# A change to a kernel

A Trainium2 kernel in Tile. Each change is traced through the code before it is run; then its result is given, and at the end why.

## The inputs

From the reference program:

~~~python
D_MODEL = 1024
BATCH = 1
SEQ = 512
DEPTH = 2
GRID_W = 64
CTX_LEN = 256
CHUNK = 128
A_GROUPS = 4
A_W = D_MODEL // 2
A_GROUP_DIM = A_W // A_GROUPS
B_HEAD_DIM = 64
B_W = D_MODEL // 2
B_HEADS = B_W // B_HEAD_DIM
WIN_H = 8
WIN_W = 16
MIX_IN = 2 * A_W + 3 * B_W
MIX_OUT = A_W + B_W
CONV_K = 31
CONV_W = D_MODEL
FFN = 4 * D_MODEL
N_EVEN = (DEPTH + 1) // 2
N_ODD = DEPTH // 2
EPS = 1e-6
NEG = -1e30
kernel_name = "hybrid_gmlp_natten_conformer_dit"
_drawn_inputs = setup_inputs
def setup_inputs(seed: int = 0) -> dict:
    key = jax.random.key(seed)
    ks = jax.random.split(key, 24)
    f32 = jnp.float32
    nrm = lambda k, shape, s: jax.random.normal(k, shape, f32) * s
    D = D_MODEL
    return {
        "x": nrm(ks[0], (BATCH, SEQ, D), 1.0),
        "c": nrm(ks[1], (BATCH, D), 1.0),
        "ctx": nrm(ks[2], (BATCH, CTX_LEN, D), 1.0),
        "c_ctx": nrm(ks[3], (D,), 1.0),
        "w_mod": nrm(ks[4], (DEPTH, D, 6 * D), 0.5 * D ** -0.5),
        "b_mod": nrm(ks[5], (DEPTH, 6 * D), 0.02),
        "norm_g": 1.0 + nrm(ks[6], (DEPTH, 2, D), 0.05),
        "w_in": nrm(ks[7], (N_EVEN, D, MIX_IN), D ** -0.5),
        "w_out": nrm(ks[8], (N_EVEN, MIX_OUT, D), MIX_OUT ** -0.5),
        "ln_v_g": 1.0 + nrm(ks[9], (N_EVEN, A_W), 0.05),
        "w_sp": nrm(ks[10], (N_EVEN, A_GROUPS, CHUNK, CHUNK), CHUNK ** -0.5),
        "b_sp": 1.0 + nrm(ks[11], (N_EVEN, A_GROUPS, CHUNK), 0.1),
        "rpb": nrm(ks[12], (N_EVEN, B_HEADS, 2 * WIN_H - 1, 2 * WIN_W - 1), 0.1),
        "w_pw1": nrm(ks[13], (N_ODD, D, 2 * CONV_W), D ** -0.5),
        "b_pw1": nrm(ks[14], (N_ODD, 2 * CONV_W), 0.02),
        "w_dw": nrm(ks[15], (N_ODD, CONV_K, CONV_W), CONV_K ** -0.5),
        "b_dw": nrm(ks[16], (N_ODD, CONV_W), 0.02),
        "ln_c_g": 1.0 + nrm(ks[17], (N_ODD, CONV_W), 0.05),
        "ln_c_b": nrm(ks[18], (N_ODD, CONV_W), 0.02),
        "w_pw2": nrm(ks[19], (N_ODD, CONV_W, D), CONV_W ** -0.5),
        "b_pw2": nrm(ks[20], (N_ODD, D), 0.02),
        "w_ff1": nrm(ks[21], (DEPTH, D, FFN), D ** -0.5),
        "w_ff2": nrm(ks[22], (DEPTH, FFN, D), FFN ** -0.5),
        "final_g": 1.0 + nrm(ks[23], (D,), 0.05),
    }
def setup_inputs(seed=0):
    import zlib
    import numpy as np
    out = dict(_drawn_inputs(seed))
    spreads = {}
    factors = {'ctx': 129.424,
     'ln_v_g': 7.194,
     'b_sp': 3.472,
     'rpb': 52.464,
     'b_pw1': 8.0,
     'b_dw': 8.0,
     'ln_c_g': 6.062,
     'ln_c_b': 28.23,
     'b_pw2': 8.0,
     'c_ctx': 8.0}
    for name, (base, spread) in spreads.items():
        noise = np.random.default_rng([zlib.crc32(name.encode()), seed]).standard_normal(out[name].shape)
        drawn = base * np.exp(spread * noise) if base else spread * noise
        out[name] = __import__('jax').numpy.asarray(drawn.astype(out[name].dtype))
    for name, factor in factors.items():
        out[name] = (out[name] * factor).astype(out[name].dtype)
    return out
~~~

## The kernel

This version passes the check below. Parts that the changes do not touch are left out, as marked.

~~~python
import math
from collections import deque
from contextlib import ExitStack
import numpy as np
import concourse.bass as bass
import concourse.tile as tile
from concourse import mybir
from concourse._compat import with_exitstack
F32 = mybir.dt.float32
F32R = mybir.dt.float32r
AF = mybir.ActivationFunctionType
ALU = mybir.AluOpType
AX = mybir.AxisListType
P = 128
D = 1024
KC = D // P
T = 512
TC = 256
H = T // 2
EPS = 1e-6
NEG = -1e30
CONV_K = 31
PAD = CONV_K // 2
VECTOR_CONV = (1, 2, 3)
V_BMOD = 0
V_NG = V_BMOD + 96
V_FG = V_NG + 32
V_LNV = V_FG + 8
V_BPW1 = V_LNV + 4
V_WDW = V_BPW1 + 16
V_BDW = V_WDW + 8 * CONV_K
V_LCG = V_BDW + 8
V_LCB = V_LCG + 8
V_BPW2 = V_LCB + 8
NV = V_BPW2 + 8
C_ID = 0
C_ANTI = C_ID + P
C_HEAD = C_ANTI + P
C_TAP = C_HEAD + 2
C_MASK = C_TAP + 32
NC_ = C_MASK + 3 * 256
KSTART = [0, 8, 24, 32]
KKIND = [0, 1, 1, 2]
SHIFT = [0, -8, -8, -16]
@with_exitstack
def body(ctx: ExitStack, tc: tile.TileContext, I: dict, out: bass.AP):
# ... lines 47 to 49 left out
    cp = ctx.enter_context(tc.tile_pool(name="consts", bufs=1))
    wp = ctx.enter_context(tc.tile_pool(name="weights", bufs=1))
    bp = ctx.enter_context(tc.tile_pool(name="blocks", bufs=1))
    pp = ctx.enter_context(tc.tile_pool(name="psum", bufs=8, space=bass.MemoryType.PSUM))
    uid = [0]
    def nm(s):
        uid[0] += 1
        return f"{s}_{uid[0]}"
    def bank():
        return pp.tile([P, 512], F32, tag="ps", name=nm("ps"))
    def blk(dt=F32, s="b"):
        return bp.tile([P, 512], dt, tag="blk", name=nm(s), bufs=18)
    def slot(dt=F32, cols=512, s="t"):
        return bp.tile([P, cols], dt, tag="tmp", name=nm(s), bufs=6)
    def small(cols=8, s="sm"):
        return bp.tile([P, cols], F32, tag="small", name=nm(s), bufs=24)
    FULL = [(0, T)]
    HALVES = [(0, H), (H, T)]
    def mm3(ps, w, a, first, last):
        pe.matmul(ps, w[0], a[0], start=first, stop=False)
        pe.matmul(ps, w[1], a[0], start=False, stop=False)
        pe.matmul(ps, w[0], a[1], start=False, stop=last)
    def split(hi, lo, src, e=None, el=None):
        (e or act.copy)(hi, src)
        (el or dve).tensor_tensor(lo, src, hi.bitcast(F32), op=ALU.subtract)
    class Pieces:
        def __init__(self, parts):
            self.parts = parts
        def __getitem__(self, at):
            _, k, c = at
            return self.parts[k // 2][:, k % 2, c]
    class Weights:
        def __init__(self, srcs):
            self.srcs = srcs
            self.raws, self.his, self.extra = {}, {}, {}
            self.loaded = self.cut = self.used = self.freed = 0
        def load(self):
            n = self.loaded
            if n >= len(self.srcs):
                return
            self.loaded += 1
            t = wp.tile([P, KC, 256], F32, tag="raw", name=nm("raw"), bufs=2)
            sync.dma_start(t, self.srcs[n].rearrange("p (k c) -> p k c", c=256))
            self.raws[n] = t
        def piece(self, i, q, el=None):
            if q == 0:
                if i in self.extra:
                    parts = self.extra[i]()
                else:
                    hl = [wp.tile([P, KC, 256], F32R, tag=t, name=nm(t), bufs=2) for t in ("whi", "wlo")]
                    parts = [[t[:, 2 * j : 2 * j + 2, :] for j in range(4)] for t in hl]
                self.his[i] = tuple(Pieces(t) for t in parts)
            hi, lo = self.his[i]
            e = (dve, pool)[q % 2] if el == "both" else el
            split(hi.parts[q], lo.parts[q], self.raws[i][:, 2 * q : 2 * q + 2, :], el=e)
            self.cut += 1
            if q == 3:
                del self.raws[i]
                self.load()
        def pieces(self, n=1, el=None):
            for _ in range(n):
                i, q = divmod(self.cut, 4)
                held = sum(t not in self.extra for t in range(self.freed, i))
                if i >= self.loaded or (held > 1 and i not in self.extra):
                    return
                self.piece(i, q, el)
        def use(self):
            i = self.used
            self.used += 1
            while self.cut < 4 * (i + 1):
                before = self.cut
                self.pieces()
                assert self.cut > before
            return self.his.pop(i)
        def free(self):
            self.freed += 1
    ff_srcs = []
    for l in range(2):
        s = [I["w_ff1"][l, i] for i in range(4)]
        for g in range(1, 4):
            f1 = [I["w_ff1"][l, 4 * g + i] for i in range(4)]
            f2 = [I["w_ff2"][l, g - 1, i] for i in range(4)]
            s += [f1[0]] + (f2 + f1[1:] if g < 3 else f2[:3] + f1[1:] + f2[3:])
        ff_srcs.append(s + [I["w_ff2"][l, 3, i] for i in range(4)])
    w_in = I["w_in"]
    W = Weights([w_in[i] for i in (4, 5, 8, 9, 6, 7, 2, 3, 0, 1)] + [I["w_out"][i] for i in range(4)]
                + ff_srcs[0] + [I["w_pw1"][i] for i in range(8)] + [I["w_pw2"][i] for i in range(4)]
                + ff_srcs[1])
    aux = deque()
    def work(us):
        while aux and us > 0:
            queue = aux[0]
            cost, go = queue.popleft()
            go()
            us -= cost
            if not queue:
                aux.popleft()
            elif len(aux) > 1:
                aux[0], aux[1] = aux[1], aux[0]
    def steps(m, w, c, acts, evac, t0=0, t1=T, ks=range(KC), every=2):
        ks = list(ks)
        ps = bank()[:, : t1 - t0]
        for n, k in enumerate(ks):
            mm3(ps, (w[0][:, k, c : c + P], w[1][:, k, c : c + P]),
                (acts[k][0][:, t0:t1], acts[k][1][:, t0:t1]), n == 0, n == len(ks) - 1)
            if n % every == every - 1 and n < len(ks) - 1:
                yield
        evac(m, ps, t0, t1)
        yield
    def run(gen):
        for _ in gen:
            pass
    def together(ms, acts, evac, t0=0, t1=T, ks=range(KC), hook=None):
        ks = list(ks)
        pss = [bank()[:, : t1 - t0] for _ in ms]
        for n, k in enumerate(ks):
            a = acts[k][0][:, t0:t1], acts[k][1][:, t0:t1]
            for (m, w, c), ps in zip(ms, pss):
                pe.matmul(ps, w[0][:, k, c : c + P], a[0], start=n == 0, stop=False)
                pe.matmul(ps, w[1][:, k, c : c + P], a[0], start=False, stop=False)
            for (m, w, c), ps in zip(ms, pss):
                pe.matmul(ps, w[0][:, k, c : c + P], a[1], start=False, stop=n == len(ks) - 1)
            if hook:
                hook(n)
        return [lambda m=m, ps=ps: evac(m, ps, t0, t1) for (m, w, c), ps in zip(ms, pss)]
    def chunk(m, w, c, acts, evac, us, ks=range(KC), t0=0, t1=T, np_=2, el=None):
        ks = list(ks)
        ps = bank()[:, : t1 - t0]
        for n, k in enumerate(ks):
            mm3(ps, (w[0][:, k, c : c + P], w[1][:, k, c : c + P]),
                (acts[k][0][:, t0:t1], acts[k][1][:, t0:t1]), n == 0, n == len(ks) - 1)
        W.pieces(np_, el)
        work(us)
        evac(m, ps, t0, t1)
    ma = ExitStack()
    mpa = ma.enter_context(tc.tile_pool(name="mixer_a", bufs=1))
    def aslot(dt=F32, s="a"):
        return mpa.tile([P, 512], dt, tag="ablk", name=nm(s), bufs=12)
    cc = slot(cols=KC * 32, s="cc").rearrange("p (k m) -> p k m", m=32)
    sync.dma_start(cc, I["cc"])
    x0 = []
    for k in range(KC):
        t = aslot(s="x0")
        x0.append(t)
        sync.dma_start(t, I["xT"][:, k, :])
    st = ExitStack()
    sp = st.enter_context(tc.tile_pool(name="start", bufs=1))
    wmA = []
    def graw():
        return wp.tile([P, 2048], F32, tag="graw", name=nm("graw"), bufs=1)
    def load_wmA(i):
        w = graw() if i == 0 else sp.tile([P, 2048], F32, name=f"wmA{i}")
        sync.dma_start(w, I["wmA"][i])
        wmA.append(w.rearrange("p (k n) -> p k n", k=2))
    vec = cp.tile([P, NV], F32, name="vec")
    sync.dma_start(vec, I["vec"])
    kon = cp.tile([P, NC_], F32, name="kon")
    sync.dma_start(kon[:, :C_MASK], I["kon"][:, :C_MASK])
    for i in range(4):
        load_wmA(i)
    W.load()
    W.load()
    for i in range(4, 8):
        load_wmA(i)
    ctile = []
    for k in range(0, KC, 2):
        t = aslot(s="ctx")
        sync.dma_start(t.rearrange("p (a b) -> p a b", b=TC), I["ctxT"][:, k : k + 2, :])
        ctile += [t[:, :TC], t[:, TC:]]
    sync.dma_start(kon[:, C_MASK:], I["kon"][:, C_MASK:])
    ident = kon[:, C_ID : C_ID + P]
    anti = kon[:, C_ANTI : C_ANTI + P]
    ones = cp.tile([P, P], F32, name="ones")
    pool.memset(ones, 1.0)
    epsc = cp.tile([P, 1], F32, name="epsc")
    pool.memset(epsc, EPS)
    expo = cp.tile([P, 2], F32, name="expo")
    pool.memset(expo, -0.5)
    eps4 = cp.tile([P, 1], F32, name="eps4")
    pool.memset(eps4, 4 * EPS)
    def vcol(base, i, n=1):
        return vec[:, base + i : base + i + n]
    def preload(func):
        act.activation(small(1, "pre"), epsc, func)
    mods = {}
    class SumSq:
        def __init__(self, e=None):
            self.acc = self.late = None
            self.e = e or dve
        def add(self, src, t0, t1):
            if self.acc is None:
                self.acc = blk(s="acc")
                self.done = 0
            if self.done < t1:
                assert self.done == t0
                self.done = t1
                act.activation(self.acc[:, t0:t1], src, AF.Square)
                return
            sq = slot(cols=t1 - t0, s="sq")
            act.activation(sq, src, AF.Square)
            self.flush()
            self.late = sq, t0, t1
        def flush(self):
            if self.late:
                sq, t0, t1 = self.late
                self.e.tensor_tensor(self.acc[:, t0:t1], self.acc[:, t0:t1], sq, op=ALU.add)
                self.late = None
        def total(self, t0, t1):
            self.flush()
            self.ps = bank()[:, : t1 - t0]
            pe.matmul(self.ps, ones, self.acc[:, t0:t1], start=True, stop=True)
        def rstd(self, t0, t1):
            r = slot(cols=t1 - t0, s="rstd")
            act.activation(r, self.ps, AF.Sqrt, bias=epsc, scale=1.0 / D)
            dve.reciprocal(r, r)
            return r
    def gain(norm, s):
        t = small(8, "gs")
        dve.scalar_tensor_tensor(t, s, 1.0, vcol(V_NG, norm * 8, 8), op0=ALU.add, op1=ALU.mult)
        return t
    def modulate(items, r, alt):
        low = None
        for k, (src, gs, sh, hi, lo) in enumerate(items):
            t = slot(cols=src.shape[-1], s="t")
            dve.scalar_tensor_tensor(t, src, gs, r, op0=ALU.mult, op1=ALU.mult)
            if alt(k):
                act.activation(t, t, AF.Identity, bias=sh)
                act.copy(hi, t)
            else:
                act.activation(hi, t, AF.Identity, bias=sh)
            if low:
                low()
            def low(t=t, sh=sh, hi=hi, lo=lo, k=k):
                if alt(k):
                    pool.tensor_tensor(lo, t, hi.bitcast(F32), op=ALU.subtract)
                else:
                    dve.scalar_tensor_tensor(lo, t, sh, hi.bitcast(F32), op0=ALU.add, op1=ALU.subtract)
            yield
        low()
        yield
    def pair(s="h"):
        return blk(F32R, s + "hi"), blk(F32R, s + "lo")
    sc = blk(s="sc")[:, : KC * 32].rearrange("p (k m) -> p k m", m=32)
    act.activation(sc, cc, AF.Silu)
# ... lines 294 to 300 left out
    def mod_products(f, k0, k1):
        if k0 == 0:
            pmod[f] = bank()[:, :256]
        for k in range(k0, k1):
            for g in range(4):
                pe.matmul(pmod[f][32 * g : 32 * g + 32, :], sc[:, k, :],
                          wmA[4 * f + k // 2][:, k % 2, g * 256 : (g + 1) * 256],
                          start=k == 0, stop=k == KC - 1)
    def mod_columns(f):
        pm = pmod[f]
        ms = slot(cols=256, s="ms")
        act.copy(ms, pm)
        pmt = bank()[:, :256]
        for j in range(2):
            pe.transpose(pmt[:, j * P : (j + 1) * P], ms[:, j * P : (j + 1) * P], ident)
        m = cp.tile([P, 2, 2, 4], F32, name=f"modA{f}")
        gs = cp.tile([P, 2, 4], F32, name=f"gsA{f}")
# ... lines 318 to 326 left out
    def colA(v, k):
        f, j = divmod(k, 4)
        return gsA[f][:, v, j : j + 1], modA[f][:, v, 0, j : j + 1]
    h = [pair() for _ in range(KC)]
    q0 = [bank() for _ in range(4)]
    def first_products(k0, k1):
        for k in range(k0, k1):
            for n in range(4):
                w, c = wqk[n // 2], (n % 2) * P
                mm3(q0[n], (w[0][:, k, c : c + P], w[1][:, k, c : c + P]), h[k], k == 0, k == KC - 1)
    def first_operand(f):
        return modulate([(x0[k], *colA(0, k), h[k][0], h[k][1]) for k in range(4 * f, 4 * f + 4)], r0,
                        lambda k: False)
    cB = cp.tile([P, D], F32, name="cB")
    for i in range(2):
        pb = bank()
        for k in range(4):
            dgc = slot(cols=P, s="dgc")
            pool.tensor_scalar(dgc, ident, sc[:, 4 * i + k, 0:1], None, op0=ALU.mult)
            pe.matmul(pb[:, k * P : (k + 1) * P], ones, dgc, start=True, stop=True)
        act.copy(cB[:, i * 512 : (i + 1) * 512], pb)
    mod_products(0, 0, 8)
    mod_columns(0)
# ... lines 350 to 358 left out
    W.piece(1, 2)
    run(mod)
    W.piece(0, 3, pool)
    W.piece(1, 3)
# ... lines 363 to 371 left out
    for k in range(KC):
        cs.add(ctile[k], 0, TC)
    run(first_operand(1))
    st.close()
    first_products(4, 5)
# ... lines 377 to 380 left out
    for l, q in gemv_srcs:
        mods[(l, q)] = cp.tile([P, 8], F32, name=f"mod{l}{q}")
    gemv_tile = {}
    gpool = [None, 1]
    gs_ = ExitStack()
    def gemv_load(i):
        if i < 40:
            if gpool[0] and i % 2:
                t = gpool[0].tile([P, 2048], F32, tag="graw2", name=nm("graw2"), bufs=1)
            else:
                t = graw()
            sync.dma_start(t, I["wmB"][i])
            gemv_tile[i] = t
    def gemv(j):
        i, e = divmod(j, 2)
        l, q = gemv_srcs[j // 8]
        wv = gemv_tile[i][:, e * D : (e + 1) * D]
        dve.tensor_tensor_reduce(
            out=wv, in0=wv, in1=cB, scale=1.0, scalar=vcol(V_BMOD, l * 48 + q * 8 + j % 8),
            op0=ALU.mult, op1=ALU.add, accum_out=mods[(l, q)][:, j % 8 : j % 8 + 1])
        if e:
            del gemv_tile[i]
            while gpool[1] < (i + 3 if gpool[0] else i + 2):
                gemv_load(gpool[1])
                gpool[1] += 1
    def queue_gemv(j0, j1):
        jobs = [(1.2, lambda j=j: gemv(j)) for j in range(j0, j1)]
        if aux:
            aux[0].extend(jobs)
        else:
            aux.append(deque(jobs))
    mix = ExitStack()
    mp = mix.enter_context(tc.tile_pool(name="mixer", bufs=1))
    def mslot(dt=F32, s="m"):
        return mp.tile([P, 512], dt, tag="mblk", name=nm(s), bufs=14)
    def perm(t):
        return t.rearrange("p (b r c) -> p r b c", b=8, r=8)
    def tok(t):
        return t.rearrange("p (r b c) -> p r b c", b=8, r=8)
# ... lines 420 to 435 left out
    def first_v():
        ts = [mp.tile([P, 512], F32R, tag="s", name=nm("w3"), bufs=4) for _ in range(4)]
        lo = wp.tile([P, 2048], F32R, tag="graw", name=nm("w3"), bufs=1)
        return [[t.rearrange("p (k c) -> p k c", c=256) for t in
                 (ts if e == 0 else [lo[:, 512 * q : 512 * q + 512] for q in range(4)])] for e in range(2)]
# ... lines 441 to 450 left out
    def ctx_k(p_, w, c):
        ps = bank()[:, :TC]
        for k in range(KC):
            mm3(ps, (w[0][:, k, c : c + P], w[1][:, k, c : c + P]), hc[k], k == 0, k == KC - 1)
            if k == 3:
                yield
        t = mslot(F32R, "kc")
        act.copy(t[:, :TC], ps)
        dve.tensor_tensor(t[:, TC:], ps, t[:, :TC].bitcast(F32), op=ALU.subtract)
        kc_s[p_] = (t[:, :TC], t[:, TC:])
        yield
    def turn_v(m, t):
        v = mp.tile([P, 7, P], F32, tag="vtok", name=nm("vtok"), bufs=2)
        pa, pb = bank(), bank()
        for i in range(4):
            pe.transpose(pa[:, i * P : (i + 1) * P], t[:, i * P : (i + 1) * P], ident)
        for i in range(3):
            pe.transpose(pb[:, i * P : (i + 1) * P], t[:, i * P + 64 : (i + 1) * P + 64], ident)
        act.copy(v[:, 0:4, :].rearrange("p a b -> p (a b)"), pa)
        act.copy(v[:, 4:7, :].rearrange("p a b -> p (a b)"), pb[:, : 3 * P])
        v_s[m] = v
    later = deque()
    def evac_v(m, ps, t0, t1):
        t = aslot(s="vt")
        act.copy(perm(t), tok(ps))
        later.append(lambda: turn_v(m, t))
    def do_later():
        while later:
            later.popleft()()
    vc = [mp.tile([P, 512], F32, tag="vc", name=f"vc{i}", bufs=2) for i in range(2)]
    def ctx_v(i, w, n):
        ps = bank()[:, :256]
        for k in range(KC):
            hh, hl = hc[k][0][:, n * P : (n + 1) * P], hc[k][1][:, n * P : (n + 1) * P]
            pe.matmul(ps, hh, w[0][:, k, :], start=k == 0, stop=False)
            pe.matmul(ps, hl, w[0][:, k, :], start=False, stop=False)
            pe.matmul(ps, hh, w[1][:, k, :], start=False, stop=k == KC - 1)
            if k == 3:
                yield
        act.copy(vc[n][:, i * 256 : (i + 1) * 256], ps)
        yield
    def values(i):
        w = W.use()
        for e in range(2):
            yield from steps(2 * i + e, w, e * P, h, evac_v)
        yield from ctx_v(i, w, 0)
        yield from ctx_v(i, w, 1)
        W.free()
        if i == 0:
            do_later()
    def project(p_):
        w = W.use()
        yield from steps(("q", p_), w, 0, h, evac_qk)
        yield from steps(("k", p_), w, P, h, evac_qk)
        yield from ctx_k(p_, w, P)
        W.free()
    biases = mp.tile([P, 13, 256], F32, name="biases")
    pool.memset(biases[:, 12, :], 0.0)
    def load_bias(hd):
        rev = mp.tile([P, 272], F32, tag="rev", name=nm("rev"), bufs=2)
        src = I["rpb"]
        for b in range(2):
            sync.dma_start(
                rev[64 * b : 64 * b + 64, :265],
                bass.AP(src.tensor, src.offset + hd * 465 + 8 * b, [[31, 8], [1, 8], [1, 265]]))
        return rev
    def head_bias(hd, rev):
        ps = bank()
        pe.matmul(ps[:, :265], anti, rev[:, :265], start=True, stop=True)
        bt = biases[:, 3 * (hd % 4) : 3 * (hd % 4) + 3, :]
        for kind, sh in enumerate((0, -8, -16)):
# ... lines 522 to 530 left out
    gmv = mp.tile([P, 4, 4, 2], F32, name="gmv")
    gn, u_s = {}, {}
    def gelu2(dst, ps, n):
        t = slot(cols=n, s="gelu")
        act.activation(t, ps, AF.Square, scale=math.sqrt(0.044715))
        dve.scalar_tensor_tensor(t, t, 1.0, ps, op0=ALU.add, op1=ALU.mult)
        act.activation(t, t, AF.Tanh, scale=math.sqrt(2.0 / math.pi))
        dve.scalar_tensor_tensor(dst, t, 1.0, ps, op0=ALU.add, op1=ALU.mult)
    def gate(i):
        w = W.use()
        for n in range(4):
            ps = bank()[:, :256]
            for k in range(KC):
                hh, hl = h[k][0][:, n * P : (n + 1) * P], h[k][1][:, n * P : (n + 1) * P]
                pe.matmul(ps, hh, w[0][:, k, :], start=k == 0, stop=False)
                pe.matmul(ps, hl, w[0][:, k, :], start=False, stop=False)
                pe.matmul(ps, hh, w[1][:, k, :], start=False, stop=k == KC - 1)
                if k == 3:
                    yield
            if i == 0:
                gn[n] = mslot(s="gn")
            gt = gn[n][:, i * 256 : (i + 1) * 256]
            gelu2(gt, ps, 256)
            for e in range(2):
                bs = small(6, "bs")
                dve.bn_stats(bs, gt[:, e * P : (e + 1) * P])
                dve.bn_aggr(gmv[:, n, 2 * i + e, :], bs)
            yield
        W.free()
    def gate_norm():
        sd = mp.tile([P, 16], F32, name="gsd")
        act.activation(sd, gmv[:, :, :, 1].rearrange("p a b -> p (a b)"), AF.Sqrt, bias=eps4)
        dve.reciprocal(sd, sd)
        for n in range(4):
            for g in range(4):
                dve.tensor_scalar(gn[n][:, g * P : (g + 1) * P], gn[n][:, g * P : (g + 1) * P],
                                  gmv[:, n, g, 0:1], sd[:, 4 * n + g : 4 * n + g + 1],
                                  op0=ALU.subtract, op1=ALU.mult)
    def evac_u(m, ps, t0, t1):
        u_s[m] = mslot(s="u")
        gelu2(u_s[m], ps, T)
    def content(i):
        w = W.use()
        for e in range(2):
            yield from steps(2 * i + e, w, e * P, h, evac_u)
        W.free()
    units = [(p_, j) for p_ in range(4) for j in range(4)]
    sm, pts, po, yb, tot = {}, {}, {}, {}, {}
    def scores(u):
        p_, j = units[u]
        b0 = KSTART[j] // 8
        if j == 0:
            tot[p_] = mp.tile([P, 8], F32, tag="tot", name=nm("tot"), bufs=2)
        kk = tuple(k_s[p_][i][:, b0 * 64 : b0 * 64 + 256] for i in range(2))
        pss = []
        for e in range(2):
            hd = 2 * p_ + e
            ps = bank()
            qh = tuple(q_s[hd][i][:, j * P : (j + 1) * P] for i in range(2))
            mm3(ps[:, :256], qh, kk, True, True)
            mm3(ps[:, 256:], qh, kc_s[p_], True, True)
            pss.append(ps)
        res = []
        for e in range(2):
            hd = 2 * p_ + e
            s = mp.tile([P, 512], F32, tag="s", name=nm("s"), bufs=4)
# ... lines 597 to 605 left out
    def turn(u):
# ... lines 607 to 610 left out
        for e in range(2):
# ... lines 612 to 615 left out
            t = mp.tile([P, 512], F32, tag="pt", name=nm("pt"), bufs=2)
            (dve.tensor_copy if e else act.copy)(t, pt)
            pts[u].append(t)
        del sm[u]
    def weigh(u):
# ... lines 621 to 623 left out
        b0 = KSTART[j] // 8
        i0 = b0 // 2 if b0 % 2 == 0 else 4 + b0 // 2
        for i in range(4):
            for e in range(2):
                hd = 2 * p_ + e
                lv = v_s[p_][:, i0 + i, e * 64 : e * 64 + 64] if i < 2 else vc[i - 2][:, hd * 64 : hd * 64 + 64]
                pe.matmul(po[p_][e * 64 : e * 64 + 64, j * P : (j + 1) * P], lv,
                          pts[u][e][:, i * P : (i + 1) * P], start=i == 0, stop=i == 3)
        del pts[u]
        if j == 3:
            pr = bank()
            for i in range(4):
                for e in range(2):
                    pe.matmul(pr[64 * e : 64 * e + 64, i * P : (i + 1) * P],
                              tot[p_][:, 4 * e + i : 4 * e + i + 1].to_broadcast([P, 64]), ident,
                              start=True, stop=True)
            rs = slot(s="rs")
            act.copy(rs, pr)
            b = aslot(s="yb")
            dve.tensor_tensor(tok(b), perm(po[p_]), perm(rs), op=ALU.mult)
            yb[p_] = b
    revs = {hd: load_bias(hd) for hd in range(2)}
    run(ctx_k(0, wqk[0], P))
    W.free()
    run(ctx_k(1, wqk[1], P))
    W.free()
    for n, _ in enumerate(values(0)):
# ... lines 651 to 656 left out
    def filling():
        yield from values(1)
        yield from project(2)
        yield from project(3)
        for name, s in (("bsp", I["b_sp"].partition_broadcast(P)), ("wsp", I["w_spT"])):
            gate_in[name] = mslot(s=name).rearrange("p (g q) -> p g q", q=P)
            sync.dma_start(gate_in[name], s)
        yield from gate(0)
        yield from gate(1)
        yield from content(0)
        yield from content(1)
    fill = filling()
    nfill = [0]
    def more(n):
        for _ in range(n):
            if next(fill, 1) is None:
                nfill[0] += 1
            W.pieces(1)
    NU = len(units)
    for u in range(NU):
# ... lines 677 to 682 left out
        if u >= 1:
            turn(u - 1)
        if p_ < 3 and j in (0, 1):
            revs[2 * p_ + 2 + j] = load_bias(2 * p_ + 2 + j)
        if p_ < 3 and j in (1, 2):
            head_bias(2 * p_ + 1 + j, revs.pop(2 * p_ + 1 + j))
        more(1)
        work(2 if u < 12 else 0)
        if u in (7, 11):
            later.popleft()()
        if u >= 8:
            more(1)
    weigh(NU - 2)
    turn(NU - 1)
    more(2)
    weigh(NU - 1)
    gate_norm()
    more(100)
    y = {}
    for p_ in range(4):
        y[4 + p_] = pair(s="y")
        split(y[4 + p_][0], y[4 + p_][1], yb[p_])
    for g in range(4):
        ps = bank()
        for n in range(4):
            pe.matmul(ps[:, n * P : (n + 1) * P], gn[n][:, g * P : (g + 1) * P], gate_in["wsp"][:, g, :],
                      start=True, stop=True)
        s = slot(s="sg")
        dve.scalar_tensor_tensor(
            s.rearrange("p (n q) -> p n q", q=P), ps.rearrange("p (n q) -> p n q", q=P),
            vcol(V_LNV, g), gate_in["bsp"][:, g : g + 1, :].to_broadcast([P, 4, P]), op0=ALU.mult, op1=ALU.add)
        dve.scalar_tensor_tensor(s, s, 0.5, u_s[g], op0=ALU.mult, op1=ALU.mult)
        y[g] = pair(s="y")
        split(y[g][0], y[g][1], s)
    mix.close()
    ma.close()
    xp = ctx.enter_context(tc.tile_pool(name="stream", bufs=1))
    x = xp.tile([P, KC, T], F32, name="x")
    for i in range(2):
        sync.dma_start(x[:, 4 * i : 4 * i + 4, :], I["xT"][:, 4 * i : 4 * i + 4, :])
    def residual(gate, ss):
        def evac(m, ps, t0, t1):
            dve.scalar_tensor_tensor(x[:, m, t0:t1], ps, gate[:, m : m + 1], x[:, m, t0:t1],
                                     op0=ALU.mult, op1=ALU.add)
            if ss is not None:
                ss.add(x[:, m, t0:t1], t0, t1)
        return evac
    def norm_between(acts, evac, ss, norm, l, qs, qc, evac_next, ids, third, ks=range(KC),
                     between=lambda: None):
        (a0, a1), (b0, b1) = HALVES
        hs = [pair() for _ in range(KC)]
        W.extra[W.used + 2] = third
        w = W.use()
        for i in range(2):
            chunk(4 + i, w, i * P, acts, evac, 0, ks, np_=4, el="both")
        W.free()
        gs = gain(norm, mods[(l, qc)])
        sh = mods[(l, qs)]
        w = W.use()
        def halves(t0, t1, r):
            return modulate([(x[:, k, t0:t1], gs[:, k : k + 1], sh[:, k : k + 1],
                              hs[k][0][:, t0:t1], hs[k][1][:, t0:t1]) for k in range(KC)], r,
                            lambda k: k % 2 == 1)
        def go(gen, n=1):
            for _ in range(n):
                next(gen, None)
        chunk(6, w, 0, acts, evac, 0, ks, a0, a1, 3, "both")
        seven = together([(7, w, P)], acts, evac, a0, a1, ks)[0]
        seven()
        W.pieces(1, pool)
        box = {}
        def hook(n):
            if n == 4:
                ss.total(a0, a1)
                box["a"] = halves(a0, a1, ss.rstd(a0, a1))
        six = together([(6, w, 0)], acts, evac, b0, b1, ks, hook)[0]
        ma_ = box["a"]
        six()
        go(ma_, 2)
        seven = together([(7, w, P)], acts, evac, b0, b1, ks)[0]
        W.free()
        go(ma_, 2)
        seven()
        between()
        go(ma_)
        v0 = W.use()
        v1 = W.use()
        four = [(m, v, c) for m, v, c in zip(ids, (v0, v0, v1, v1), (0, P, 0, P))]
        def hook(n):
            if n == 2:
                ss.total(b0, b1)
                box["b"] = halves(b0, b1, ss.rstd(b0, b1))
            go(ma_)
            if n > 3:
                go(box["b"])
        ea = together(four, hs, evac_next, a0, a1, hook=hook)
        def hook(n):
            if n < 4:
                ea[n]()
            go(box["b"])
            if n > 3:
                W.pieces(1, "both")
        eb = together(four, hs, evac_next, b0, b1, hook=hook)
        W.free()
        W.free()
        for e in eb:
            e()
            W.pieces(1)
        return hs
    preload(AF.Sqrt)
    ss = SumSq()
    order = [4, 5, 6, 7, 0, 1, 2, 3]
    res = residual(mods[(0, 2)], ss)
    w = W.use()
    evs = together([(0, w, 0), (1, w, P)], y, res, ks=order)
    W.free()
    for e in evs:
        e()
    w = W.use()
    for i in range(2):
        chunk(2 + i, w, i * P, y, res, 0, order, el="both")
    W.free()
    def mlp(l, lead, us, tail):
        ff = ExitStack()
        if not l:
            gpool[0] = gs_.enter_context(tc.tile_pool(name="graw2", bufs=1))
        fp = ff.enter_context(tc.tile_pool(name=f"hidden{l}", bufs=1))
        ss = SumSq()
        hid = {}
        def evac1(m, ps, t0, t1):
            if m not in hid:
                hid[m] = tuple(fp.tile([P, T], F32R, tag="hid", name=nm("hid"), bufs=32) for _ in range(2))
            hi, lo = hid[m][0][:, t0:t1], hid[m][1][:, t0:t1]
            z = slot(cols=t1 - t0, s="z")
            act.activation(z, ps, AF.Relu)
            dve.tensor_tensor(z, z, z, op=ALU.mult)
            split(hi, lo, z)
        def third():
            ts = [[fp.tile([P, T], F32R, tag="hid", name=nm("w3"), bufs=32) for _ in range(2)] for _ in range(4)]
            return [[t[e].rearrange("p (k c) -> p k c", c=256) for t in ts] for e in range(2)]
        h = lead(evac1, [(0, i) for i in range(4)], third)
        def ff1(g, i):
            w = W.use()
            for e in range(2):
                chunk((g, 2 * i + e), w, e * P, h, evac1, us)
            W.free()
        def ff2(g, i):
            acts = [hid[(g, k)] for k in range(KC)]
            w = W.use()
            ev = residual(mods[(l, 5)], ss if g == 3 else None)
            for e in range(2):
                chunk(2 * i + e, w, e * P, acts, ev, us)
            W.free()
        ff1(0, 2)
        ff1(0, 3)
        for g in range(1, 4):
            ff1(g, 0)
            n2 = 4 if g < 3 else 3
            for i in range(n2):
                ff2(g - 1, i)
            for i in range(1, 4):
                ff1(g, i)
            for i in range(n2, 4):
                ff2(g - 1, i)
        for i in range(2):
            ff2(3, i)
        r = tail([hid[(3, k)] for k in range(KC)], residual(mods[(l, 5)], ss), ss, ff, third)
        return r
    queue_gemv(24, 80)
    TP = T + 2 * PAD + 1
    cv = {}
    def conv_begin():
        conv = ExitStack()
        vp = conv.enter_context(tc.tile_pool(name="conv", bufs=1))
        cv["stack"], cv["vp"] = conv, vp
        wq = vp.tile([P, KC, 32], F32, name="wq")
        sync.dma_start(wq, I["w_taps"])
        cv["wq"] = wq
        cv["matrices"] = {}
        cv["y"], cv["g"], cv["y4"] = {}, {}, {}
        preload(AF.Sigmoid)
    def evac_glu(m, ps, t0, t1):
        kind, c = m
        if kind == "g":
            sg = slot(cols=t1 - t0, s="sg")
            act.activation(sg, ps, AF.Sigmoid, bias=vcol(V_BPW1, 8 + c))
            cv["g"][c, t0] = sg
            return
        vp = cv["vp"]
        if c not in cv["y"]:
            yt = vp.tile([P, TP], F32, tag="ypad", name=nm("ypad"), bufs=6)
# ... lines 874 to 881 left out
        z = vp.tile([P, T], F32, name=nm("zc"), tag="zc", bufs=8)
        zs[c] = z
        if c in VECTOR_CONV:
            def tap(k):
                if k == 0:
                    dve.tensor_scalar(z, yt[:, 0:T], vcol(V_WDW, c * CONV_K), vcol(V_BDW, c),
                                      op0=ALU.mult, op1=ALU.add)
                else:
                    dve.scalar_tensor_tensor(z, yt[:, k : k + T], vcol(V_WDW, c * CONV_K + k), z,
                                             op0=ALU.mult, op1=ALU.add)
            jobs = [(0.7, lambda k=k: tap(k)) for k in range(CONV_K)]
            aux.append(deque(jobs + [(1.8, lambda: take(c, dve))]))
        else:
            for g in range(4):
                y4 = vp.tile([P, T + 28], F32, tag="y4", name=nm("y4"), bufs=12)
                for u in range(4):
                    to, of = y4[32 * u : 32 * u + 32], yt[32 * g : 32 * g + 32, u : u + T + 28]
                    if c == 7 and g == 3:
                        act.copy(to, of)
                    else:
                        sync.dma_start(to, of)
                cv["y4"][c, g] = y4
    zs = {}
    def conv_weights(c):
        n = len(cv["matrices"]) % 2
        wd = cv["matrices"][c] = cv["wd"][:, n * 1024 : n * 1024 + 1024].rearrange("p (a b) -> p a b", b=32)
        pool.tensor_tensor(
            wd, kon[:, C_TAP : C_TAP + 32].unsqueeze(1).to_broadcast([P, 32, 32]),
            cv["wq"][:, c].unsqueeze(2).to_broadcast([P, 32, 32]), op=ALU.mult)
    def conv_steps(c, t0, t1):
        wd = cv["matrices"][c]
        ps = bank()[:, : t1 - t0]
        for k in range(8):
            if k == 3:
                yield
            for g in range(4):
                pe.matmul(ps[32 * g : 32 * g + 32, :], wd[:, g * 8 + k, :],
                          cv["y4"][c, g][:, 4 * k + t0 : 4 * k + t1], start=k == 0, stop=k == 7)
        act.activation(zs[c][:, t0:t1], ps, AF.Identity, bias=vcol(V_BDW, c))
        yield
    def conv_pe(c, t0=0, t1=T):
        run(conv_steps(c, t0, t1))
    def colsum(ps, t):
        pe.matmul(ps, ones, t, start=True, stop=True)
    def take(c, e, t0=0, t1=T):
        m0 = cv["m0"]
        lsum, lsq = cv["sums", e is pool]
        z = zs[c][:, t0:t1]
        e.tensor_tensor(z, z, m0[:, t0:t1], op=ALU.subtract)
        if (e is pool) not in cv["begun"]:
            cv["begun"].add(e is pool)
            e.tensor_copy(lsum[:, t0:t1], z)
            act.activation(lsq[:, t0:t1], z, AF.Square)
        else:
            sq = slot(cols=t1 - t0, s="sq")
            act.activation(sq, z, AF.Square)
            e.tensor_tensor(lsum[:, t0:t1], lsum[:, t0:t1], z, op=ALU.add)
            e.tensor_tensor(lsq[:, t0:t1], lsq[:, t0:t1], sq, op=ALU.add)
    def conv_module(h):
        vp = cv["vp"]
        cv["sums", False] = tuple(vp.tile([P, T], F32, name=nm("lsum")) for _ in range(2))
        cv["sums", True] = cB[:, :T], cB[:, T:]
        cv["begun"] = set()
        (a0, a1), (b0, b1) = HALVES
        def glu(c):
            w = W.use()
            chunk(("g", c), w, 0, h, evac_glu, 4.0, el=pool)
            chunk(("a", c), w, P, h, evac_glu, 4.0, el=pool)
            W.free()
# ... lines 951 to 955 left out
        def biased(ms):
            for m in ms:
                act.activation(x[:, m, :], x[:, m, :], AF.Identity, bias=bg[:, m : m + 1])
# ... lines 959 to 965 left out
        cv["m0"] = vp.tile([P, T], F32, name="m0")
        ps = bank()
# ... lines 968 to 987 left out
        for i in range(2):
            dve.tensor_tensor(cv["sums", False][i], cv["sums", False][i], cv["sums", True][i], op=ALU.add)
        lsum, lsq = cv["sums", False]
        ch = [pair(s="ch") for _ in range(KC)]
        stat = {}
        def sums(t0, t1):
            ps = bank()[:, :4]
            for i in range(4):
                b = t0 + i % 2 * P
                pe.matmul(ps[:, i : i + 1], (lsum, lsq)[i // 2][:, b : b + P], ones[:, :1], start=True, stop=True)
            q = small(8, "q")
            dve.tensor_scalar(q[:, 0:4], ps, 1.0 / D, None, op0=ALU.mult)
            dve.tensor_tensor(q[:, 4:6], q[:, 0:2], q[:, 0:2], op=ALU.mult)
            dve.scalar_tensor_tensor(q[:, 4:6], q[:, 2:4], EPS, q[:, 4:6], op0=ALU.add, op1=ALU.subtract)
            pool.tensor_tensor(q[:, 2:4], q[:, 4:6], expo, op=ALU.pow)
            stat[t0] = q
        def stats(t0, t1):
            q = stat[t0]
            ps = bank()
            for i in range(4):
                pe.matmul(ps[:, i * P : (i + 1) * P], q[:, i : i + 1].to_broadcast([P, P]), ident,
                          start=True, stop=True)
            r = vp.tile([P, T], F32, tag="mur", name=nm("mur"), bufs=2)
            act.copy(r[:, :H], ps[:, :H])
            act.copy(r[:, H:], ps[:, H:])
            stat[t0] = r
        def normed(t0, t1):
            mu, r = stat[t0][:, :H], stat[t0][:, H:]
            for i in range(KC + 2):
                if i < KC:
                    z = zs[i][:, t0:t1]
                    (pool if i % 2 else dve).tensor_tensor(z, z, mu, op=ALU.subtract)
                if 0 < i < KC + 1:
                    z = zs[i - 1][:, t0:t1]
                    dve.tensor_tensor(z, z, r, op=ALU.mult)
                if i > 1:
                    k = i - 2
                    split(ch[k][0][:, t0:t1], ch[k][1][:, t0:t1], zs[k][:, t0:t1], el=pool if k % 2 else dve)
                if 0 < i < KC + 1:
                    act.activation(z, z, AF.Silu, scale=vcol(V_LCG, i - 1), bias=vcol(V_LCB, i - 1))
                yield
        def go(gen, n=1):
            for _ in range(n):
                next(gen, None)
        take(6, dve, a0, a1)
        conv_pe(7, a0, a1)
# ... lines 1034 to 1039 left out
        na = normed(a0, a1)
        go(na)
        next(last)
        go(na, 2)
        take(6, dve, b0, b1)
        go(na)
        take(7, dve, b0, b1)
        ss = SumSq()
        g1 = mods[(1, 2)]
        evac = residual(g1, ss)
        w0, w1 = W.use(), W.use()
        def hook(n):
            go(na)
            if n == 2:
                sums(b0, b1)
            if n == 4:
                stats(b0, b1)
                cv["nb"] = normed(b0, b1)
            if n > 4:
                go(cv["nb"])
        four = [(0, w0, 0), (1, w0, P), (2, w1, 0), (3, w1, P)]
        evA = together(four, ch, evac, a0, a1, hook=hook)
        nb = cv["nb"]
        for k in range(4):
            evA[k]()
            go(nb)
        go(nb, 9)
        preload(AF.Sqrt)
        evB = together(four, ch, evac, b0, b1, hook=lambda n: W.pieces(1) if n > 5 else None)
        W.free()
        W.free()
        W.pieces(2)
        for e in evB:
            e()
        cv["stack"].close()
        gs_.close()
        return ch, evac, ss
    def lead0(evac, ids, third):
        return norm_between(y, res, ss, 1, 0, 3, 4, evac, ids, third, order)
    def tail0(acts, ev, ss, ff, third):
        while aux:
            work(1)
        def free_gemv():
            ts = [wp.tile([P, 2048], F32R, tag="graw", name=nm("w3"), bufs=1),
                  gpool[0].tile([P, 2048], F32R, tag="graw2", name=nm("w3"), bufs=1)]
            return [[t[:, 512 * q : 512 * q + 512].rearrange("p (k c) -> p k c", c=256) for q in range(4)]
                    for t in ts]
        def between():
            ff.close()
            conv_begin()
        return norm_between(acts, ev, ss, 2, 1, 0, 1, evac_glu, [("g", 0), ("a", 0), ("g", 1), ("a", 1)],
                            free_gemv, between=between)
    h = mlp(0, lead0, 1.2, tail0)
    ch, ev, ssc = conv_module(h)
    def lead1(evac, ids, third):
        return norm_between(ch, ev, ssc, 3, 1, 3, 4, evac, ids, third)
    def tail1(acts, ev, ss, ff, third):
        w = W.use()
        for i in range(2):
            chunk(4 + i, w, i * P, acts, ev, 0)
        W.free()
        w = W.use()
        for t0, t1 in HALVES:
            evs = together([(6, w, 0), (7, w, P)], acts, ev, t0, t1)
            for e in evs:
                e()
            ss.total(t0, t1)
            r = ss.rstd(t0, t1)
            o = wp.tile([P, KC, H], F32, tag="raw", name=nm("o"), bufs=2)
            for k in range(KC):
                dve.scalar_tensor_tensor(o[:, k, :], x[:, k, t0:t1], vcol(V_FG, k), r, op0=ALU.mult, op1=ALU.mult)
                if k % 4 == 3:
                    sync.dma_start(out[:, k - 3 : k + 1, t0:t1], o[:, k - 3 : k + 1, :])
        ff.close()
    mlp(1, lead1, 0, tail1)
def _layout(inp):
    g = {k: np.asarray(v) for k, v in inp.items()}
    f = np.float32
    def cols(v):
        return v.reshape(-1, P).T
    def wt(w):
        k, n = w.shape
        return w.reshape(k // P, P, n // 256, 256).transpose(2, 1, 0, 3).reshape(n // 256, P, (k // P) * 256)
    a = {}
    a["xT"] = g["x"][0].reshape(T, KC, P).transpose(2, 1, 0)
    a["ctxT"] = g["ctx"][0].reshape(TC, KC, P).transpose(2, 1, 0)
    cc = np.zeros((P, KC, 32), f)
    cc[:, :, 0] = cols(g["c"][0])
    cc[:, :, 1] = cols(g["c_ctx"])
    a["cc"] = cc
    wm = g["w_mod"]
    a["wmA"] = wm[0][:, :2048].reshape(4, 2, P, 2, 2, 512).transpose(4, 0, 2, 1, 3, 5).reshape(8, P, 2048)
    rest = np.concatenate([wm[0][:, 2048:].T, wm[1].T], 0)
    a["wmB"] = rest.reshape(40, 2, P, D).transpose(0, 2, 1, 3).reshape(40, P, 2 * D)
    vec = [cols(g["b_mod"]), cols(g["norm_g"]), cols(g["final_g"]), cols(g["ln_v_g"]), cols(g["b_pw1"]),
           g["w_dw"][0].reshape(CONV_K, KC, P).transpose(2, 1, 0).reshape(P, KC * CONV_K),
           cols(g["b_dw"]), cols(g["ln_c_g"]), cols(g["ln_c_b"]), cols(g["b_pw2"])]
    a["vec"] = np.concatenate(vec, 1)
    kon = np.zeros((P, NC_), f)
# ... lines 1139 to 1141 left out
    for kind, sh in enumerate((0, -8, -16)):
        key = np.arange(256)
        wrel = sh + (key // 64) * 8 + key % 8
        lo = c - 8
        if kind == 0:
            lo = np.maximum(lo, 0)
        if kind == 2:
            lo = np.minimum(lo, 0)
        ok = (wrel[None, :] >= lo[:, None]) & (wrel[None, :] < lo[:, None] + 16)
        kon[:, C_MASK + kind * 256 : C_MASK + (kind + 1) * 256] = np.where(ok, 0.0, NEG)
    kon[:64, C_HEAD] = 0.125
    kon[64:, C_HEAD + 1] = 0.125
    kon[:, C_TAP : C_TAP + 32] = np.tile(np.eye(32), (4, 1))
# ... lines 1155 to 1171 left out
def kernel(**inputs):
    import concourse.bacc as _bacc
    from concourse.bass_utils import run_bass_kernel_spmd as _run
    nc = _bacc.Bacc("TRN2", target_bir_lowering=False, num_devices=1)
    arrays, args = {}, {}
    for name, a in _layout(inputs).items():
        arrays[f"in_{name}_dram"] = a
        args[name] = nc.dram_tensor(f"in_{name}_dram", a.shape, mybir.dt.from_np(a.dtype), kind="ExternalInput").ap()
    out = nc.dram_tensor("out_0_dram", (P, KC, T), F32, kind="ExternalOutput").ap()
# ... lines 1181 to 1186 left out
~~~

## The check

Each version is built for the chip and then run in the instruction-level simulator with its race detector on. The run must end, and the outputs must be finite and agree with the reference within bounds. A version can fail by a data race, a semaphore race, a deadlock, NaN or inf, wrong values, a read of memory that it has not written, or a refusal by the build. The simulator fills memory that was never written with NaN and refuses most reads of bytes that still belong to an earlier tile. Tile gives a tile its slot at its first write; tiles of one tag take their slots in the order in which the code first writes them, while other ready work may be reordered; a deadlock over slots is found when the kernel is built. The race detector takes semaphore waits and drains, with what follows from them, as order. Queue order serves between TensorE's matmuls and transposes, except in the row-tile case below; on another engine it does not order a compute instruction's write after an earlier compute instruction's read, whatever the distance. It also counts as data races, when nothing orders them, two engines on one PSUM bank and 32-partition quadrant, reads included; two matmuls from different row tiles of one tiling mode into one bank and quadrant; and two Pool instructions in which different Q7 cores both read or both write the same 16 partitions, the cores being counted from each operand's start partition. A wait on an engine's compute instruction covers its earlier compute instructions. Most reads of SBUF or PSUM bytes last written under another tensor's name are refused, padding included.

## Change 1, to the kernel above

~~~diff
--- before.py
+++ after.py
@@ -154,10 +154,10 @@
                 (acts[k][0][:, t0:t1], acts[k][1][:, t0:t1]), n == 0, n == len(ks) - 1)
             if n % every == every - 1 and n < len(ks) - 1:
                 yield
-        evac(m, ps, t0, t1)
+        run(evac(m, ps, t0, t1))
         yield
     def run(gen):
-        for _ in gen:
+        for _ in gen or ():
             pass
     def together(ms, acts, evac, t0=0, t1=T, ks=range(KC), hook=None):
         ks = list(ks)
@@ -180,7 +180,7 @@
                 (acts[k][0][:, t0:t1], acts[k][1][:, t0:t1]), n == 0, n == len(ks) - 1)
         W.pieces(np_, el)
         work(us)
-        evac(m, ps, t0, t1)
+        run(evac(m, ps, t0, t1))
     ma = ExitStack()
     mpa = ma.enter_context(tc.tile_pool(name="mixer_a", bufs=1))
     def aslot(dt=F32, s="a"):
@@ -728,7 +728,7 @@
                 ss.add(x[:, m, t0:t1], t0, t1)
         return evac
     def norm_between(acts, evac, ss, norm, l, qs, qc, evac_next, ids, third, ks=range(KC),
-                     between=lambda: None):
+                     between=lambda: None, staged=True):
         (a0, a1), (b0, b1) = HALVES
         hs = [pair() for _ in range(KC)]
         W.extra[W.used + 2] = third
@@ -776,8 +776,14 @@
             if n > 3:
                 go(box["b"])
         ea = together(four, hs, evac_next, a0, a1, hook=hook)
+        parts = []
         def hook(n):
-            if n < 4:
+            if n < 4 and staged:
+                if n == 0:
+                    parts.extend(e() for e in ea)
+                for e in parts:
+                    go(e)
+            elif n < 4:
                 ea[n]()
             go(box["b"])
             if n > 3:
@@ -786,7 +792,7 @@
         W.free()
         W.free()
         for e in eb:
-            e()
+            run(e())
             W.pieces(1)
         return hs
     preload(AF.Sqrt)
@@ -815,8 +821,12 @@
             hi, lo = hid[m][0][:, t0:t1], hid[m][1][:, t0:t1]
             z = slot(cols=t1 - t0, s="z")
             act.activation(z, ps, AF.Relu)
+            yield
             dve.tensor_tensor(z, z, z, op=ALU.mult)
-            split(hi, lo, z)
+            yield
+            act.copy(hi, z)
+            yield
+            dve.tensor_tensor(lo, z, hi.bitcast(F32), op=ALU.subtract)
         def third():
             ts = [[fp.tile([P, T], F32R, tag="hid", name=nm("w3"), bufs=32) for _ in range(2)] for _ in range(4)]
             return [[t[e].rearrange("p (k c) -> p k c", c=256) for t in ts] for e in range(2)]
@@ -1088,7 +1098,7 @@
             ff.close()
             conv_begin()
         return norm_between(acts, ev, ss, 2, 1, 0, 1, evac_glu, [("g", 0), ("a", 0), ("g", 1), ("a", 1)],
-                            free_gemv, between=between)
+                            free_gemv, between=between, staged=False)
     h = mlp(0, lead0, 1.2, tail0)
     ch, ev, ssc = conv_module(h)
     def lead1(evac, ids, third):
~~~

### Trace

1. Hunks in the diff's order.
 - `steps`: `evac(m, ps, t0, t1)` becomes `run(evac(m, ps, t0, t1))`. `run` iterates `gen or ()`. These affect the evacuations of the `ps` banks.
 - `chunk`: the same wrapping.
 - `norm_between` gains `staged=True`.
 - The hook of the `b0, b1` pass: with `staged`, it builds four generators at n == 0 and advances each once per n < 4. This touches tag `tmp` (6 slots), tag `hid` (32) and the four banks of `ea`.
 - The `eb` loop: `e()` becomes `run(e())`.
 - `evac1` becomes a generator with three yields, and `split` is written out.
 - `tail0` passes `staged=False`.

2. `run` is called inside `steps` and `chunk`, and is defined in `body` before either generator or function is executed. Does it survive a plain evacuation? `residual`'s `evac`, `evac_v` and `evac_u` fall off the end and give None, so `None or ()` is an empty loop. The side effects already happened in the call. `evac_glu` ends its "g" branch with a bare `return`, and its printed remainder has no yield, so it also gives None. `evac_qk` is left out; nothing printed shows it returning a value, and its result was discarded before.

3. A generator that nobody advances would emit nothing, leaving `hid` unwritten. Who calls `evac1`?
 - `ff1` through `chunk`: `run` exhausts it.
 - `lead(evac1, ...)`, through `lead0` and `lead1`, as `evac_next` of `norm_between`. There it reaches `together(four, hs, evac_next, a0, a1, ...)` and the same for b. `together` returns lambdas whose result is `evac(...)`, here a generator.
 
 The lambdas of `eb` go through `run(e())`. Those of `ea` go through `parts`. `seven()`, `six()`, the `evs` of the first `w_out` weight, `evA`/`evB` and `tail1` call lambdas over `residual`, which is not a generator. No caller of `evac1` drops it.

4. Does four advances complete `ea`? The generator's segments are:
 - first next: hid tiles made, `slot`, Relu, yield;
 - second: `z*z`, yield;
 - third: `act.copy(hi, z)`, yield;
 - fourth: `lo` subtraction, then StopIteration, which `next(gen, None)` swallows.
 
 `together` calls the hook for n = 0..7, and n = 0, 1, 2, 3 meet `n < 4 and staged`. That is exactly four advances for each of four parts. At n = 4 to 7 the `elif n < 4` is false too. Everything is written by n = 3.

5. Closure details. `parts` is created before `hook`; the generator expression `e() for e in ea` is consumed at once by `extend`. Each lambda has `m=m, ps=ps` bound as defaults. `t0, t1` come from that `together` call, namely 0 and 256. In `evac1`, `if m not in hid` runs at the first advance, n = 0, so `eb` later finds all four ids present and writes columns 256..512 of the same tiles. No second tile is made.

6. PSUM. The eb pass allocates four banks with its k = 0 matmuls while `ea` still holds four, eight in total, equal to `bufs=8`. `ss.total(b0, b1)` took one bank at n == 2 of the previous pass, whose reader is the Sqrt in `rstd`, issued right there. That bank can be released without any eb result. The ea banks have one reader each, Relu, and all four now come at n = 0 rather than spread over n = 0..3. Release gets earlier, not later. Each reader follows the full accumulation over k = 0..7 of `ea`, as a data dependency.

7. Tag `tmp`, six slots: here the change is real. Previously one z was finished within one hook; now four are live from n = 0 to n = 3. Who else holds a slot? After the ea pass, `box["b"]` was advanced at n = 4, 5, 6, 7, that is items 0..3. Live are `r` of half b (read by items 4..7) and `t3`, whose `low` is deferred. The half a generator made its five advances before `ea` and the rest at n = 0..3, so its `r` and last t are done. The sum-of-squares `sq` tiles were flushed by `total`.
 - n = 0: z0..z3 give 6 live, then `t4` wants a seventh. `low` for item 3 is after `t4` in code: `alt(3)` is true, so it is `pool.tensor_tensor(lo, t, hi...)`.
 - n = 1: four multiplies, then `t5` with r, t4, z0..z3 live; low 4 is a DVE instruction written after `t5`'s DVE instruction.
 - n = 2: copies, then `t6`; low 5 is on Pool.
 - n = 3: subtractions free all four z, then `t7`.

8. Is that a deadlock? A cycle needs every holder's last reader to depend on the blocked first write or on a later `tmp` first write. For `t5`: low 4 reads t4, `sh`, and hi 4, and writes `hs[4][1]`, a tile whose slot was taken in half a. It depends on no new `tmp` tile. The z chain needs z, a `hid` slot for `hi` and `lo`, and nothing from `t5`. Only `r` waits for `t7`. In code order DVE would meet `t5` before low 4, but slot order binds only first writes of one tag; the scheduler may place ready work ahead of a tile that has no slot. Low 4 is ready, it runs, t4 is freed and `t5` proceeds. The same holds for `t4` with low 3 and `t6` with low 5. The tightness costs time but closes no ring.

9. Could the z chain be stuck on `hid` instead? `third` took 8 tiles for weight `used + 2`, and `ea` makes 8 more: 16 of 32. First-write order turns from hi0, lo0, hi1, ... into hi0..hi3, lo0..lo3, with every one having a free slot. In `mlp(1)` the pool is a fresh `hidden1`, with the same count. Later groups ask for the third weight's tiles back, whose readers are the matmuls of these two passes, unchanged. This chain always advances.

10. Operands of eb's matmuls: k = 4 needs hi 4 (hook 0) and lo 4 (hook 1); k = 7 needs item 7 (hook 3) and low 7 (hook 4). `go(box["b"])` still runs once per hook, after the staged work, so every read follows its write in code.

11. Engine legality: the ACT Relu reads PSUM and writes SBUF, DVE multiplies in place, ACT copies F32 to F32R, DVE subtracts. These are the operations and engines that `split` chose by default. Multiply, copy and subtract of one z remain data-dependent through z and hi, and Tile puts the waits between them. Between the four parts, tiles differ. Numbers are bit-equal.

12. `tail0` with `evac_glu`: `staged=False` keeps `ea[n]()`. Without it, `parts` would hold None and `next(None, None)` would raise. Its `eb` uses `run(None)`, harmless.

13. Weighing: the callers, counts and data order close on printed lines. The riskiest new demand is the seventh `tmp` tile `t5` at n = 1, closed by `low`'s operands in `modulate`, which need no further slot. The remaining doubt is how strictly the scheduler holds DVE order when a slot is missing, plus the unseen `evac_qk`. The forecast is a pass.

Verdict before the run: it passes the check (chance of passing: 87 in 100).

### Result

The version deadlocked.

~~~text
DeadlockException: Deadlock detected!
Tile raw_591_3319 (needed by I-3320, InstDMACopy from kernel.py::92) is waiting for a slot of tag 'raw' of pool 'weights' (bufs=2); all of that tag's slots are held by raw_535_2862, raw_544_2938.
Tile t_586_3214 (needed by I-3215, InstTensorScalarPtr from kernel.py::274) is waiting for a slot of tag 'tmp' of pool 'blocks' (bufs=6); all of that tag's slots are held by rstd_563_3076, t_585_3194, z_575_3180, z_578_3184, z_581_3188, z_584_3192.
If the tiles on a line above must be live at the same time, raise bufs= for their tag or give some of them another tag.
  line 1191, in kernel: with tile.TileContext(nc) as tc:
~~~

## Trying a fix

The first line is a follow-on wait of tag `raw`; the fault is in the second. `t_586_3214` is `t5` of `modulate`, made at hook n = 1 of the eb pass, and I-3215 writes it on DVE. Its holders are half b's `rstd_563_3076`, `t4` (`t_585_3194`) and `z_575`, `z_578`, `z_581`, `z_584`: 1 + 1 + 4 = 6, all of `tmp`. `t4` is released only by `low` of item 4, a DVE instruction written after `t5`'s; the z tiles are released only by the DVE subtractions at n = 3. Step 8 dismissed the ring by letting `low` 4 pass `t5`; the deadlock implies that it did not. The line `parts.extend(e() for e in ea)`, with the common advance, sets it off. A repair can emit `low` k-1 before `t` k asks for a slot. Doing that in `modulate` keeps the staging and needs no space.

~~~diff
--- before.py
+++ after.py
@@ -271,4 +271,6 @@
         low = None
         for k, (src, gs, sh, hi, lo) in enumerate(items):
+            if low:
+                low()
             t = slot(cols=src.shape[-1], s="t")
             dve.scalar_tensor_tensor(t, src, gs, r, op0=ALU.mult, op1=ALU.mult)
@@ -278,6 +280,4 @@
             else:
                 act.activation(hi, t, AF.Identity, bias=sh)
-            if low:
-                low()
             def low(t=t, sh=sh, hi=hi, lo=lo, k=k):
                 if alt(k):
~~~

With `low` first, each t has its last reader in code before the next t is written. At n = 1 the live tiles are `r`, four z and `t5`, six of six; n = 0 and n = 2 close the same way through Pool. The subtractions at n = 3 precede `t7`. Values, yields and space stay the same, and every other caller of `modulate` needs fewer slots. The remaining risk is the count fitting exactly, or a second ring hidden by this one. Chance of passing: 85 in 100.

The patched version passed the check.

The pass confirms that having item k-1's `low` ahead of item k's `t` removes the ring with `bufs=6` and the staging intact; the patched version was not run on a chip. The patch cures the fault for the check. It does not show the scheduler's exact rule. It changes the written order in every caller of `modulate`: the next product is no longer written between ACT's `hi` and the `low` that reads it.

## Why change 1 failed

The deciding rule is inferred from the deadlock and borne out by the pass: later DVE work did not pass the DVE instruction waiting for a slot. Item 4's `low` would otherwise have had its operands.

Before the change `ea[n]()` finished each `z`, subtraction included, before the next `t`, so the old order inside `modulate` always had a slot to spare.

On a chip. The build stops while the instructions are being ordered, so no program exists and nothing reaches a chip.

On a chip. The build stops while the instructions are being ordered, so no program exists and nothing reaches a chip.

The trace in hindsight. Step 8 went wrong: "the scheduler may place ready work ahead of a tile that has no slot. Low 4 is ready, it runs", and with it "closes no ring". Step 7 had counted the seventh tile and noted that `low` 4 is a DVE instruction written after `t5`'s. Step 8 then took the check's statement that other ready work may be reordered as a promise that same-engine work would overtake the blocked write.

At hook 0 the release was `low` 3 on Pool, a different engine, and `t4` did get its slot. "The same holds for `t4` with low 3 and `t6` with low 5" merged these different cases.

Step 9's "This chain always advances" is false too: the `hid` slots were free, but the subtractions were behind `t5` on DVE. Step 13 named the right tile and even the right doubt, how strictly DVE order is held, but still closed the case with `low`'s operands, which say nothing about its place behind `t5` on DVE.

To carry over. When a change splits an evacuation into stages and so keeps more tiles of a shared tag alive, count the tag at each first write. If the count passes `bufs`, look for a release that precedes the write in code, or one on another engine that neither needs the blocked write nor stands behind an instruction that does; do not count on a later release on the same engine overtaking the blocked write.
